# Rework of the attention output projection (slot tags, banks and step plan), with interleaved second-half transposes in the FFN, a log-step prefix sum in the forget gates, and scheduling hints

A Trainium2 kernel in Tile, reviewed for correctness before it was run.

## The reference

~~~python
import math
import jax, jax.numpy as jnp
from jax import lax
import numpy as np
D_MODEL = 1024
BATCH = 1
SEQ = 1024
DEPTH = 2
N_A_LAYERS = DEPTH // 2
N_B_LAYERS = DEPTH - N_A_LAYERS
A_HEADS = 8
A_HEAD_DIM = D_MODEL // A_HEADS // 2
B_HEADS = 16
B_HEAD_DIM = D_MODEL // B_HEADS
D_FF = 2816
CONV_WIDTH = 3
N_BUCKETS = 32
MAX_DISTANCE = 128
Q_BLOCK = 128
RMS_EPS = 1e-6
SUBLN_EPS = 1e-5
NEG_INF = -1e30
kernel_name = "yoco_diffattn_fox_convffn"
def rms_norm(x, gain, eps=RMS_EPS):
    xf = x.astype(jnp.float32)
    y = xf * lax.rsqrt(jnp.mean(xf * xf, axis=-1, keepdims=True) + eps)
    return (y * gain.astype(jnp.float32)).astype(x.dtype)
def t5_bucket(dist):
    max_exact = N_BUCKETS // 2
    d = jnp.maximum(dist, 0)
    log_ratio = jnp.log(jnp.maximum(d, 1).astype(jnp.float32) / max_exact) / math.log(MAX_DISTANCE / max_exact)
    large = jnp.minimum(max_exact + (log_ratio * (N_BUCKETS - max_exact)).astype(jnp.int32), N_BUCKETS - 1)
    return jnp.where(d < max_exact, d, large)
def lambda_init_fn(layer_idx):
    return 0.8 - 0.6 * math.exp(-0.3 * layer_idx)
def diff_attention(x, w_qkv, w_o, lam_q1, lam_k1, lam_q2, lam_k2, subln_g, rel_bias, lambda_init):
    B, S, _ = x.shape
    qkv = x @ w_qkv
    nq = 2 * A_HEADS * A_HEAD_DIM
    q, k, v = jnp.split(qkv, [nq, 2 * nq], axis=-1)
    q = q.reshape(B, S, A_HEADS, 2, A_HEAD_DIM).astype(jnp.float32) * (A_HEAD_DIM ** -0.5)
    k = k.reshape(B, S, A_HEADS, 2, A_HEAD_DIM).astype(jnp.float32)
    v = v.reshape(B, S, A_HEADS, 2 * A_HEAD_DIM).astype(jnp.float32)
    lam = (jnp.exp(jnp.sum(lam_q1.astype(jnp.float32) * lam_k1.astype(jnp.float32)))
           - jnp.exp(jnp.sum(lam_q2.astype(jnp.float32) * lam_k2.astype(jnp.float32)))
           + lambda_init)
    outs = []
    for i in range(S // Q_BLOCK):
        q0 = i * Q_BLOCK
        k_end = q0 + Q_BLOCK
        dist = jnp.arange(q0, k_end)[:, None] - jnp.arange(k_end)[None, :]
        bias = jnp.moveaxis(rel_bias[t5_bucket(dist)].astype(jnp.float32), -1, 0)
        logits = jnp.einsum('bqhcd,bkhcd->bchqk', q[:, q0:k_end], k[:, :k_end]) + bias[None, None]
        logits = jnp.where(dist >= 0, logits, NEG_INF)
        p = jax.nn.softmax(logits, axis=-1)
        attn = p[:, 0] - lam * p[:, 1]
        outs.append(jnp.einsum('bhqk,bkhe->bqhe', attn, v[:, :k_end]))
    o = jnp.concatenate(outs, axis=1)
    o = rms_norm(o, subln_g, SUBLN_EPS) * (1.0 - lambda_init)
    return o.reshape(B, S, A_HEADS * 2 * A_HEAD_DIM).astype(x.dtype) @ w_o
def shared_kv(h, kv_norm, w_kvf, b_f):
    B, S, _ = h.shape
    kvf = rms_norm(h, kv_norm) @ w_kvf
    k, v, f_logit = jnp.split(kvf, [B_HEADS * B_HEAD_DIM, 2 * B_HEADS * B_HEAD_DIM], axis=-1)
    k = k.reshape(B, S, B_HEADS, B_HEAD_DIM).astype(jnp.float32)
    v = v.reshape(B, S, B_HEADS, B_HEAD_DIM).astype(jnp.float32)
    log_f = jax.nn.log_sigmoid(f_logit.astype(jnp.float32) + b_f.astype(jnp.float32))
    c = jnp.cumsum(log_f, axis=1)
    return k, v, jnp.transpose(c, (0, 2, 1))
def forgetting_attention(x, w_q, w_o, k, v, c):
    B, S, _ = x.shape
    q = (x @ w_q).reshape(B, S, B_HEADS, B_HEAD_DIM).astype(jnp.float32) * (B_HEAD_DIM ** -0.5)
    outs = []
    for i in range(S // Q_BLOCK):
        q0 = i * Q_BLOCK
        k_end = q0 + Q_BLOCK
        dist = jnp.arange(q0, k_end)[:, None] - jnp.arange(k_end)[None, :]
        decay = c[:, :, q0:k_end, None] - c[:, :, None, :k_end]
        logits = jnp.einsum('bqhd,bkhd->bhqk', q[:, q0:k_end], k[:, :k_end]) + decay
        logits = jnp.where(dist >= 0, logits, NEG_INF)
        p = jax.nn.softmax(logits, axis=-1)
        outs.append(jnp.einsum('bhqk,bkhd->bqhd', p, v[:, :k_end]))
    o = jnp.concatenate(outs, axis=1)
    return o.reshape(B, S, B_HEADS * B_HEAD_DIM).astype(x.dtype) @ w_o
def conv_ffn(x, w_in, conv_w, conv_b, w_out):
    u = x @ w_in
    u = lax.conv_general_dilated(u, conv_w[:, None, :].astype(u.dtype), window_strides=(1,),
                                 padding=[(CONV_WIDTH - 1, 0)],
                                 dimension_numbers=('NWC', 'WIO', 'NWC'),
                                 feature_group_count=2 * D_FF) + conv_b
    gate, val = jnp.split(u, 2, axis=-1)
    return (jax.nn.gelu(gate) * val) @ w_out
def setup_inputs(seed: int = 0) -> dict:
    key = jax.random.key(seed)
    ks = iter(jax.random.split(key, 32))
    nrm = lambda shape, s: jax.random.normal(next(ks), shape, jnp.float32) * s
    gain = lambda shape: 1.0 + nrm(shape, 0.05)
    D, F = D_MODEL, D_FF
    return {
        "x": nrm((BATCH, SEQ, D), 1.0),
        "rel_bias": nrm((N_BUCKETS, A_HEADS), 0.2),
        "a_norm_pre": gain((N_A_LAYERS, D)),
        "a_norm_post": gain((N_A_LAYERS, D)),
        "a_w_qkv": nrm((N_A_LAYERS, D, 3 * 2 * A_HEADS * A_HEAD_DIM), D ** -0.5),
        "a_lam_q1": nrm((N_A_LAYERS, A_HEAD_DIM), 0.1),
        "a_lam_k1": nrm((N_A_LAYERS, A_HEAD_DIM), 0.1),
        "a_lam_q2": nrm((N_A_LAYERS, A_HEAD_DIM), 0.1),
        "a_lam_k2": nrm((N_A_LAYERS, A_HEAD_DIM), 0.1),
        "a_subln": gain((N_A_LAYERS, 2 * A_HEAD_DIM)),
        "a_w_o": nrm((N_A_LAYERS, 2 * A_HEADS * A_HEAD_DIM, D), D ** -0.5),
        "kv_norm": gain((D,)),
        "w_kvf": jnp.concatenate([nrm((D, 2 * B_HEADS * B_HEAD_DIM), D ** -0.5),
                                  nrm((D, B_HEADS), 0.1 * D ** -0.5)], axis=-1),
        "b_f": 3.0 + nrm((B_HEADS,), 0.1),
        "b_norm_pre": gain((N_B_LAYERS, D)),
        "b_norm_post": gain((N_B_LAYERS, D)),
        "b_w_q": nrm((N_B_LAYERS, D, B_HEADS * B_HEAD_DIM), D ** -0.5),
        "b_w_o": nrm((N_B_LAYERS, B_HEADS * B_HEAD_DIM, D), D ** -0.5),
        "ffn_norm_pre": gain((DEPTH, D)),
        "ffn_norm_post": gain((DEPTH, D)),
        "ffn_w_in": nrm((DEPTH, D, 2 * F), D ** -0.5),
        "ffn_conv_w": nrm((DEPTH, CONV_WIDTH, 2 * F), CONV_WIDTH ** -0.5),
        "ffn_conv_b": nrm((DEPTH, 2 * F), 0.02),
        "ffn_w_out": nrm((DEPTH, F, D), F ** -0.5),
    }
def reference(x, rel_bias, a_norm_pre, a_norm_post, a_w_qkv, a_lam_q1, a_lam_k1, a_lam_q2, a_lam_k2,
              a_subln, a_w_o, kv_norm, w_kvf, b_f, b_norm_pre, b_norm_post, b_w_q, b_w_o,
              ffn_norm_pre, ffn_norm_post, ffn_w_in, ffn_conv_w, ffn_conv_b, ffn_w_out):
    h = x
    for l in range(DEPTH):
        if l < N_A_LAYERS:
            a = diff_attention(rms_norm(h, a_norm_pre[l]), a_w_qkv[l], a_w_o[l],
                               a_lam_q1[l], a_lam_k1[l], a_lam_q2[l], a_lam_k2[l],
                               a_subln[l], rel_bias, lambda_init_fn(l))
            h = h + rms_norm(a, a_norm_post[l])
        else:
            if l == N_A_LAYERS:
                k_sh, v_sh, c_sh = shared_kv(h, kv_norm, w_kvf, b_f)
            j = l - N_A_LAYERS
            a = forgetting_attention(rms_norm(h, b_norm_pre[j]), b_w_q[j], b_w_o[j], k_sh, v_sh, c_sh)
            h = h + rms_norm(a, b_norm_post[j])
        f = conv_ffn(rms_norm(h, ffn_norm_pre[l]), ffn_w_in[l], ffn_conv_w[l], ffn_conv_b[l], ffn_w_out[l])
        h = h + rms_norm(f, ffn_norm_post[l])
    return h
_drawn_inputs = setup_inputs
def setup_inputs(seed=0):
    import zlib
    import numpy as np
    out = dict(_drawn_inputs(seed))
    spreads = {}
    factors = {'a_lam_q1': 8.0, 'b_norm_pre': 3.897}
    for name, (base, spread) in spreads.items():
        noise = np.random.default_rng([zlib.crc32(name.encode()), seed]).standard_normal(out[name].shape)
        drawn = base * np.exp(spread * noise) if base else spread * noise
        out[name] = __import__('jax').numpy.asarray(drawn.astype(out[name].dtype))
    for name, factor in factors.items():
        out[name] = (out[name] * factor).astype(out[name].dtype)
    return out
~~~

## The kernel before

This version passed the check below.

Parts that the change does not touch are left out, as marked.

~~~python
import math
from contextlib import ExitStack
import concourse.bass as bass
import concourse.tile as tile
from concourse import mybir
from concourse._compat import with_exitstack
F32 = mybir.dt.float32
F32R = mybir.dt.float32r
BF16 = mybir.dt.bfloat16
AF = mybir.ActivationFunctionType
ALU = mybir.AluOpType
P = 128
D = 1024
S = 1024
NB = S // P
HALF = 512
HA = 8
HB = 16
FF = 2816
NJ = FF // P
EPS = 1e-6
SUB_EPS = 1e-5
LAM0 = 0.8 - 0.6 * math.exp(0.0)
PLAIN = 3
NBUF = {"x": 16, "wr": 2, "w": 8, "t": 28}
class Weights:
# ... lines 27 to 30 left out
    def load(self, n):
        while self.loaded < min(n, len(self.reqs)):
            ap, gain, shape = self.reqs[self.loaded][:3]
            size = shape[0] * shape[1]
            t = self.k.tile("wr", tag="wr")
# ... lines 36 to 51 left out
    def make(self, n):
        self.load(n)
        self.gained(min(n, len(self.reqs)))
        while self.split < min(n, len(self.reqs)):
# ... lines 56 to 63 left out
            hi, lo = (self.k.tile(n, F32R, tag="x" if len(shape) == 3 else "w") for n in ("wh", "wl"))
# ... lines 65 to 70 left out
            self.split += 1
    def next(self, ahead=0, far=2):
        i = self.used
        self.used += 1
# ... lines 75 to 78 left out
class Kernel:
    def __init__(self, tc, ctx, a, out):
        self.tc, self.nc, self.a, self.out = tc, tc.nc, a, out
        self.const = ctx.enter_context(tc.tile_pool(name="const", bufs=1))
        self.stat = ctx.enter_context(tc.tile_pool(name="stat", bufs=2))
        self.pools = {k: ctx.enter_context(tc.tile_pool(name=k, bufs=n)) for k, n in NBUF.items()}
        self.dram = ctx.enter_context(tc.tile_pool(name="dram", bufs=1, space=bass.MemoryType.DRAM))
        psum = ctx.enter_context(tc.tile_pool(name="ps", bufs=1, space=bass.MemoryType.PSUM))
        self.ps = psum.tile([P, 8 * HALF], F32, name="ps")
# ... lines 88 to 90 left out
    def tile(self, name, dt=F32, shape=None, tag="t"):
        self.n += 1
        shape = shape or [P, 4 * (256 + HB) if tag in ("w", "wr") else D]
        return self.pools[tag].tile(shape, dt, tag=tag, name=f"{name}{self.n}")
    def small(self, shape, name, dt=F32):
        return self.const.tile(shape, dt, name=name)
    def bank(self, b, n=HALF):
        return self.ps[:, b * HALF:b * HALF + n]
    def mbank(self, hold=False):
# ... lines 100 to 119 left out
    def setup_more(self):
# ... lines 121 to 125 left out
        lt = self.tile("lam")
        for i, n in enumerate(("lam_q1", "lam_k1", "lam_q2", "lam_k2")):
            nc.sync.dma_start(out=lt[:, i * 64:(i + 1) * 64], in_=a[n].to_broadcast([P, 64]))
        ls = self.stat.tile([P, 4], F32, tag="lam", name="lams")
# ... lines 130 to 140 left out
    def bias_table(self):
# ... lines 142 to 145 left out
        hotr = self.tile("hotr", F32R)
        nc.vector.tensor_copy(out=hotr[0:33, :384], in_=hot[0:33, :384])
        wide = [self.tile("rbw", F32R, [P, HA, P]) for _ in range(2)]
# ... lines 149 to 151 left out
        self.stages = [self.tile("stage") for _ in range(4)]
# ... lines 153 to 161 left out
    def bias_store(self):
        self.rep = self.dram.tile([P, HA * 384], F32, name="rep")
# ... lines 164 to 166 left out
    def strip(self, h):
        nc = self.nc
        t = self.tile("strip")
# ... lines 170 to 174 left out
    def rstd(self, out, ss, n, eps):
        nc = self.nc
        nc.gpsimd.tensor_scalar(out=out, in0=ss, scalar1=1.0 / n, scalar2=eps, op0=ALU.mult, op1=ALU.add)
        nc.gpsimd.tensor_tensor(out=out, in0=out, in1=self.mhalf[:, :out.shape[1]], op=ALU.pow)
    def square(self, src, ss, junk):
        return self.nc.scalar.activation(out=junk, in_=src, func=AF.Square, accum_out=ss)
    def transposes(self, xs, half, kcs, banks, gain):
        nc = self.nc
        for i, kc in enumerate(kcs):
# ... lines 184 to 191 left out
            if half == 0:
                if kc == 0:
                    self.xh, self.xl = [], []
                self.xh.append(self.tile("xh", F32R, tag=self.x_tag))
                self.xl.append(self.tile("xl", F32R, tag=self.x_tag))
# ... lines 197 to 207 left out
    def quarter(self, ps, half, kc, g):
# ... lines 209 to 212 left out
        if (half, k) not in self.xw:
            self.xw[half, k] = self.tile("xw", shape=[P, 2, HALF], tag="tx"[half])
        raw = self.xw[half, k][:, kc // 4]
        t = self.xq[kc, half] = self.tile("xq", F32R, [P, 2, HALF])
# ... lines 217 to 222 left out
    def load_post(self, gpost):
        g = self.tile("gpost")
        self.nc.sync.dma_start(out=g, in_=gpost.to_broadcast([P, D]))
        return g
    def sweep_source(self, n):
# ... lines 228 to 232 left out
        for jj in (j, j + 1):
            src = self.source(half, jj)
            s = self.tile("src", F32R, [P, 2, HALF])
            nc.scalar.copy(out=s[:, 0], in_=src)
            nc.vector.tensor_tensor(out=s[:, 1], in0=src, in1=s[:, 0], op=ALU.subtract)
            self.parts.append(s)
    def sweep(self, n, half, post, between=None):
        nc = self.nc
        for j in range(0, n, 2):
# ... lines 242 to 265 left out
    def make_post(self, gpost_ap, h_in, h_out, final):
        nc = self.nc
        g = self.load_post(gpost_ap)
        st = self.stat.tile([P, 8, 4], F32, tag="post", name="post")
# ... lines 270 to 272 left out
        def old(tb):
            if tb < NB and tb not in hold:
                t = self.tile("hold")
                nc.sync.dma_start(out=t, in_=h_in[tb * P:(tb + 1) * P, :])
                hold[tb] = t
        def end(ps):
            tb = NB - 1
            self.flush()
            f, h = self.tile("f"), hold.pop(tb)
            half = [slice(0, HALF), slice(HALF, D)]
            ss, r = st[:, tb, 2:4], st[:, tb, 1:2]
            junk = self.tile("junk")
            for i, c in enumerate(half):
                self.square(ps[:, c], ss[:, i:i + 1], junk[:, c])
                o = half[1 - i]
                nc.vector.tensor_tensor(out=f[:, o], in0=ps[:, o], in1=g[:, o], op=ALU.mult)
            nc.gpsimd.tensor_tensor(out=st[:, tb, 0:1], in0=ss[:, 0:1], in1=ss[:, 1:2], op=ALU.add)
            self.rstd(r, st[:, tb, 0:1], D, EPS)
            for c in half:
                nc.vector.scalar_tensor_tensor(
                    out=h[:, c], in0=f[:, c], scalar=r, in1=h[:, c], op0=ALU.mult, op1=ALU.add
                )
                nc.sync.dma_start(out=h_out[tb * P:(tb + 1) * P, c], in_=h[:, c])
        def post(tb, ps):
            if final and tb == NB - 1:
                return end(ps)
            f = self.tile("f")
# ... lines 300 to 302 left out
            old(tb)
            if final and tb == NB - 2:
                old(tb + 1)
            while len(self.later) > 1:
                self.pump()
            def second():
                h = hold.pop(tb)
                nc.vector.scalar_tensor_tensor(
                    out=h, in0=f, scalar=st[:, tb, 1:2], in1=h, op0=ALU.mult, op1=ALU.add
                )
                nc.sync.dma_start(out=h_out[tb * P:(tb + 1) * P, :], in_=h)
                if not final:
                    self.square(h, st[:, tb, 2:3], f)
                    self.rstd(st[:, tb, 3:4], st[:, tb, 2:3], D, EPS)
                    def third():
                        nc.vector.tensor_scalar(out=f, in0=h, scalar1=st[:, tb, 3:4], scalar2=None, op0=ALU.mult)
                        self.xs[tb] = f
                    self.later.append(third)
            self.later.append(second)
        return post
    def early(self, gain, t, banks=(0, 2, 4)):
        b0, b1, b2 = banks
        if t == 1:
            self.transposes([self.xs[i] for i in range(4)], 0, (0, 1), (b0, b0 + 1), gain)
        if t == 2:
            self.transposes([self.xs[i] for i in range(4)], 0, (2, 3), (b1, b1 + 1), gain)
        if t == 3:
            self.flush()
            self.transposes([self.xs[i] for i in range(4)], 0, (4, 5, 6, 7), (b2, b2 + 1, b0, b0 + 1), gain)
            self.second_half = lambda banks: self.transposes(
                [self.xs[i] for i in range(4, 8)], 1, range(8), banks, gain
            )
    def sweeps_begin(self, source, n, gpost, h_in, h_out, final):
        self.source, self.sourced, self.parts = source, 0, []
        self.sweep_post = self.make_post(gpost, h_in, h_out, final)
        self.sweep_source(n)
    def sweeps(self, n, gain, final):
        self.sweep(n, 0, self.sweep_post)
        self.x_tag = "x"
        self.sweep(n, 1, self.sweep_post, None if final else lambda t: self.early(gain, t))
        self.flush()
    def output_plan(self, gpost, h_in, h_out, gain, n, per):
        nc = self.nc
        self.todo = {}
        o = self.out_state = {"w": [], "raw": {}, "part": {}}
        def begin():
            self.mlast = [4, 5]
            o["post"] = self.make_post(gpost, h_in, h_out, False)
        def weight():
            o["w"].append(self.w.next(far=1))
        at = lambda step, *f: self.todo.setdefault(step, []).extend(f)
        first = n - per
        at(first, begin)
        for k in range(8):
            at(first + k * per // 8, weight)
        for tb in range(4):
            at(first + per // 4, lambda tb=tb: self.out_load(tb, 0, 6))
        eng = nc.gpsimd if per == NB else nc.vector
        at(first + 3 * per // 8, lambda: self.out_split(0, 0, 6, eng))
        for j in range(6):
            at(first + (3 + j) * per // 8, lambda j=j: self.out_mm(0, j, j + 1))
        at(n - 2, *[lambda tb=tb: self.out_load(tb, 6, 7) for tb in range(4)])
        for tb in range(1, 4):
            at(n - 2 + tb, lambda tb=tb: self.out_split(tb, 0, 6, nc.gpsimd))
        at(n + 4, *[lambda tb=tb: self.out_split(tb, 6, 7, nc.vector) for tb in range(4)])
        at(n + 4, *[lambda tb=tb: self.out_mm(tb, 0, 6) for tb in range(1, 4)])
        at(n + 4, *[lambda tb=tb: self.out_mm(tb, 6, 7) for tb in range(4)])
    def out_load(self, tb, c0, c1):
        r = self.out_state["raw"]
        if tb not in r:
            r[tb] = self.tile("oraw", shape=[P, 7, P])
        self.nc.sync.dma_start(
            out=r[tb][:, c0:c1], in_=self.o_dram[c0:c1, :, tb * P:(tb + 1) * P].rearrange("h p t -> p h t")
        )
    def out_split(self, tb, c0, c1, eng):
        nc, s = self.nc, self.out_state
        if tb not in s["part"]:
            s["part"][tb] = tuple(self.tile("o" + n, F32R, [P, 8, P], tag="w") for n in "hl")
        oh, ol = s["part"][tb]
        src = self.o_last[:, tb * P:(tb + 1) * P].unsqueeze(1) if c0 == 7 else s["raw"][tb][:, c0:c1]
        nc.scalar.copy(out=oh[:, c0:c1], in_=src)
        eng.tensor_tensor(out=ol[:, c0:c1], in0=src, in1=oh[:, c0:c1], op=ALU.subtract)
    def out_mm(self, tb, j0, j1):
        nc, s = self.nc, self.out_state
        oh, ol = s["part"][tb]
        b = 2 * ((tb + 3) % 4)
        for j in range(j0, j1):
            wh, wl = s["w"][j]
            for i, (o, wt) in enumerate(((oh, wh), (oh, wl), (ol, wh))):
                for c in range(2):
                    nc.tensor.matmul(
                        self.bank(b + c), o[:, j], wt[:, 0, c * HALF:(c + 1) * HALF],
                        start=j == 0 and i == 0, stop=j == 7 and i == 2,
                    )
    def output_rest(self, gain):
        nc, s = self.nc, self.out_state
        self.x_tag = "t"
        for tb in range(NB):
            if tb + 4 < NB:
                self.out_load(tb + 4, 0, 7)
            if tb < 4:
                self.out_split(tb, 7, 8, nc.vector)
                self.out_mm(tb, 7, 8)
            else:
                self.out_split(tb, 0, 7, nc.vector)
                self.out_split(tb, 7, 8, nc.vector)
                self.out_mm(tb, 0, 8)
            s["raw"].pop(tb)
            s["part"].pop(tb)
            if tb == 5:
                self.w.make(self.w.used + 2)
            s["post"](tb, self.ps[:, 2 * ((tb + 3) % 4) * HALF:2 * ((tb + 3) % 4) * HALF + D])
            if tb > 4:
                self.early(gain, tb - 4, (6, 0, 2))
        self.mlast = [6, 7]
    def ffn(self, l, gpost, h_in, h_out, gain, final):
        nc = self.nc
        if l == 0:
            self.conv = self.small([P, 2 * NJ, 4], "conv")
        conv = self.conv
        nc.sync.dma_start(out=conv, in_=self.a["conv"][l])
        g_dram = self.dram.tile([2, NJ, P, HALF], F32, name=f"g{l}")
        w_t = {}
        t_c = {}
        def weights(j):
            if j == NJ:
                self.w.make(self.w.used + 2)
            if j < NJ and j not in w_t:
                w_t[j] = [self.w.next(far=1), self.w.next(far=2)]
                if j >= PLAIN:
                    w_t[j] = sums(*w_t[j])
        def split(raw, tag, eng=None):
            hi, lo = (self.tile(n, F32R, [P, raw.shape[1], P], tag=tag) for n in ("sh", "sl"))
            nc.scalar.copy(out=hi, in_=raw)
            (eng or nc.vector).tensor_tensor(out=lo, in0=raw, in1=hi, op=ALU.subtract)
            return hi, lo
        def sums(g, v):
            a11, a12, a21, a22 = g[:, 0:4], g[:, 4:8], v[:, 0:4], v[:, 4:8]
            s12, s34 = (self.tile("ws", shape=[P, 8, P]) for _ in range(2))
            s1, s2, s3, s4 = s12[:, 0:4], s12[:, 4:8], s34[:, 0:4], s34[:, 4:8]
            op = nc.gpsimd.tensor_tensor
            op(out=s1, in0=a21, in1=a22, op=ALU.add)
            op(out=s2, in0=s1, in1=a11, op=ALU.subtract)
            op(out=s3, in0=a11, in1=a21, op=ALU.subtract)
            op(out=s4, in0=a12, in1=s2, op=ALU.subtract)
            gp = split(g, "w")
            vt = self.tile("vt", F32R, [P, 2, 4, P], tag="w")
            nc.scalar.copy(out=vt[:, 0], in_=a22)
            nc.vector.tensor_tensor(out=vt[:, 1], in0=a22, in1=vt[:, 0], op=ALU.subtract)
            p12, p34 = split(s12, "t"), split(s34, "t", nc.gpsimd)
            lower = lambda p: [t[:, 0:4] for t in p]
            upper = lambda p: [t[:, 4:8] for t in p]
            return {
                "a11": lower(gp), "a12": upper(gp), "a22": [vt[:, 0], vt[:, 1]],
                1: lower(p12), 2: upper(p12), 3: lower(p34), 4: upper(p34),
            }
        def token_sums(k):
            w0, w1 = self.xw[0, k], self.xw[1, k]
            b11, b21, b12, b22 = w0[:, 0], w0[:, 1], w1[:, 0], w1[:, 1]
            t12, t34 = (self.tile("tw", shape=[P, 2, HALF]) for _ in range(2))
            t1, t2, t3, t4 = t12[:, 0], t12[:, 1], t34[:, 0], t34[:, 1]
            op = (nc.gpsimd if k % 2 == 0 else nc.vector).tensor_tensor
            op(out=t1, in0=b12, in1=b11, op=ALU.subtract)
            op(out=t2, in0=b22, in1=t1, op=ALU.subtract)
            op(out=t3, in0=b22, in1=b12, op=ALU.subtract)
            op(out=t4, in0=b21, in1=t2, op=ALU.subtract)
            for n, t, eng in ((1, t12, nc.vector), (3, t34, nc.gpsimd)):
                hi, lo = (self.tile(x, F32R, [P, 2, HALF], tag="x") for x in ("th", "tl"))
                nc.scalar.copy(out=hi, in_=t)
                eng.tensor_tensor(out=lo, in0=t, in1=hi, op=ALU.subtract)
                for i in range(2):
                    t_c[n + i, k] = (hi[:, i], lo[:, i])
        def products(j, v, half):
            wh, wl = w_t[j][v]
            b = 4 * (j % 2) + 2 * v + half
            for kc in range(8):
                x = self.xq[kc, half]
                for i, (w, n) in enumerate(((wh, 0), (wh, 1), (wl, 0))):
                    nc.tensor.matmul(
                        self.bank(b), w[:, kc], x[:, n], start=kc == 0 and i == 0, stop=kc == 7 and i == 2
                    )
        def winograd(j):
            base = 4 * (j % 2)
            c11, c12, c21, c22 = (self.bank(base + i) for i in range(4))
            a = w_t[j]
            e = self.tile("e", shape=[P, 2, HALF])
            f = self.tile("f", shape=[P, 2, HALF])
            b = lambda half, k0: [(self.xq[k0 + k, half][:, 0], self.xq[k0 + k, half][:, 1]) for k in range(4)]
            t = lambda n: [t_c[n, k] for k in range(4)]
            def part(o, w, x, start):
                for k in range(4):
                    for i, (wi, xi) in enumerate(((0, 0), (0, 1), (1, 0))):
                        nc.tensor.matmul(
                            o, w[wi][:, k], x[k][xi], start=start and k == 0 and i == 0, stop=k == 3 and i == 2,
                            skip_group_check=not start,
                        )
            add = lambda out, x, y: nc.vector.tensor_tensor(out=out, in0=x, in1=y, op=ALU.add)
            part(c11, a["a11"], b(0, 0), True)
            nc.scalar.copy(out=e[:, 0], in_=c11)
            part(c22, a[2], t(2), True)
            add(f[:, 0], c22, e[:, 0])
            part(c11, a["a12"], b(0, 4), False)
            part(c22, a[3], t(3), False)
            add(f[:, 1], c22, e[:, 0])
            part(c12, a[1], t(1), True)
            add(c22, c12, f[:, 1])
            part(c21, a["a22"], t(4), True)
            add(c21, c21, f[:, 1])
            part(c12, a[4], b(1, 4), False)
            add(c12, c12, f[:, 0])
            act(j, 1)
            act(j, 0)
        g_t = {}
        def act(j, v):
            ps = self.ps[:, (4 * (j % 2) + 2 * v) * HALF:(4 * (j % 2) + 2 * v) * HALF + S]
            cw = conv[:, 2 * j + v]
            y = self.tile("y")
            nc.scalar.activation(out=y, in_=ps, func=AF.Identity, scale=cw[:, 2:3], bias=cw[:, 3:4])
            for k in (1, 2):
                nc.vector.scalar_tensor_tensor(
                    out=y[:, k:], in0=ps[:, :S - k], scalar=cw[:, 2 - k:3 - k], in1=y[:, k:], op0=ALU.mult, op1=ALU.add
                )
            if v == 0:
                nc.scalar.activation(out=y, in_=y, func=AF.Gelu_apprx_tanh)
            if j not in g_t:
                g_t[j] = y
            else:
                g = g_t.pop(j)
                nc.vector.tensor_tensor(out=g, in0=g, in1=y, op=ALU.mult)
                nc.sync.dma_start(
                    out=g_dram[:, j].rearrange("h p c -> p h c"), in_=g.rearrange("p (h c) -> p h c", h=2)
                )
        loaded = {}
        def source(half, j):
            for jj in (j - j % 2, j - j % 2 + 2, j - j % 2 + 4):
                k = (half, jj) if jj < NJ else (half + 1, jj - NJ)
                if k[0] < 2 and k not in loaded:
                    loaded[k] = self.tile("g", shape=[P, 2, HALF])
                    nc.sync.dma_start(
                        out=loaded[k], in_=g_dram[k[0], k[1]:k[1] + 2].rearrange("j p c -> p j c")
                    )
            t = loaded[half, j - j % 2]
            return t[:, j % 2]
        weights(0)
        weights(1)
        for j in (0, 1):
            for v in (0, 1):
                products(j, v, 0)
        self.second_half((1, 3, 5, 7))
        for j in range(NJ):
            if j > 0:
                weights(j + 1)
            if j == NJ - 1:
                self.sweeps_begin(source, NJ, gpost, h_in, h_out, final)
            if j < 2:
                for k in (2 * j, 2 * j + 1):
                    token_sums(k)
            if j == 2:
# ... lines 561 to 573 left out
        self.xq = None
        self.sweeps(NJ, gain, final)
    def qk_pieces(self, unit):
        nc = self.nc
        made = {}
        self.units[unit] = made
        def piece(which, half, part):
            if half == 0 and part == 0:
                made["w" + which] = self.w.next()
            if half == 1 and part == 0:
                self.w.coming()
            if part == 0:
                made["bank"] = self.mbank(True)
            wh, wl = made["w" + which]
            b = made["bank"]
            c = slice(half * HALF, (half + 1) * HALF)
            for kc in range(4 * part, 4 * part + 4):
                for i, (w, x) in enumerate(((wh, self.xh), (wh, self.xl), (wl, self.xh))):
                    nc.tensor.matmul(
                        self.bank(b), w[:, kc], x[kc][:, c], start=kc == 0 and i == 0, stop=kc == 7 and i == 2
# ... lines 594 to 598 left out
            if half == 0 and which == "q":
                made["QS"] = [self.tile("qs", F32R) for _ in range(2)]
            elif half == 0:
                made["KH"] = [self.tile("kh", F32R) for _ in range(2)]
                made["KL"] = self.tile("kl", F32R)
# ... lines 604 to 632 left out
    def v_pieces(self, pair, layer_b):
# ... lines 634 to 638 left out
        def piece(tb):
            if tb == 0:
                made["w"] = [self.w.next(), self.w.next()]
                made["V"] = [self.tile("v", F32R) for _ in range(4)]
                if gates:
                    made["f"] = self.tile("f", shape=[P, NB, HB])
# ... lines 645 to 647 left out
            if even or gates:
                made["bank"] = self.mbank(True)
            b = made["bank"]
            o = self.bank(b, width) if even or gates else self.ps[:, b * HALF + 256:b * HALF + 512]
            for kc in range(8):
                wh, wl = made["w"][kc // 4]
                for i, (w, x) in enumerate(((wh, self.xh), (wl, self.xh), (wh, self.xl))):
                    nc.tensor.matmul(
                        o, x[kc][:, tb * P:(tb + 1) * P], w[:, kc % 4],
                        start=kc == 0 and i == 0, stop=kc == 7 and i == 2,
                    )
            if even and not gates:
                return
            self.held = None
            self.used_bank(b)
            if layer_b:
                v = made["V"][tb // 2].rearrange("p (h s d) -> p h s d", h=8, s=2)
                src = self.bank(b).rearrange("p (h d) -> p h d", h=8)
                if gates:
                    v, src = v[:, 4 * (tb % 2):4 * (tb % 2) + 4], src[:, :4]
                nc.scalar.copy(out=v[:, :, 0], in_=src)
                nc.vector.tensor_tensor(out=v[:, :, 1], in0=src, in1=v[:, :, 0], op=ALU.subtract)
                if gates:
                    nc.vector.tensor_copy(out=made["f"][:, tb], in_=o[:, 256:])
            else:
                s = slice(((tb - 1) % 4) * 256, ((tb - 1) % 4) * 256 + 512)
                hi, lo = made["V"][tb // 4][:, s], made["V"][2 + tb // 4][:, s]
                nc.scalar.copy(out=hi, in_=self.bank(b))
                nc.vector.tensor_tensor(out=lo, in0=self.bank(b), in1=hi, op=ALU.subtract)
            if tb == 7:
                made.pop("w")
                if gates:
                    self.forget_gates(made.pop("f"))
        return [lambda tb=tb: piece(tb) for tb in range(NB)]
    def sbank(self, i):
        n = 1 if i < 4 else 2
        b = self.sring + self.sring % n
        self.sring = (b + n) % 4
        return b % 4
    def scores(self, made, c, i, b, qz):
        nc = self.nc
        w = P * (i + 1)
        first = min(512, max(256, w)) if w != 640 else 384
        start = b * HALF + (HALF - first if w > HALF else 0)
        for n0, n1 in ((0, first), (first, w)) if w > HALF else ((0, first),):
            o = self.ps[:, start + n0:start + n1]
            q = slice(i * P, (i + 1) * P)
            nc.tensor.matmul(o, made["QS"][c][:, q], made["KH"][c][:, n0:n1], start=True, stop=False)
            nc.tensor.matmul(o, qz, made["KL"][:, n0:n1], start=False, stop=True)
        return self.ps[:, start:start + w]
    def alone(self, made, c, i, tile, clear):
        op = self.nc.gpsimd
        up, other = (slice(x * 64, x * 64 + 64) for x in (c, 1 - c))
        if clear:
            op.tensor_scalar(
                out=tile[other], in0=self.ident[other], scalar1=0.0, scalar2=1.0, op0=ALU.mult, op1=ALU.mult
            )
        op.tensor_copy(out=tile[up], in_=made["QS"][c][up, i * P:(i + 1) * P])
    def softmax(self, s, t, other, w, mn, l):
        nc = self.nc
        self.latest = nc.vector.tensor_tensor_reduce(
            out=t[:, :w], in0=s, in1=other, scale=1.0, scalar=3e38, op0=ALU.add, op1=ALU.min, accum_out=mn
        )
        nc.scalar.activation(out=t[:, :w], in_=t[:, :w], func=AF.Exp, scale=-1.0, bias=mn, accum_out=l)
    def turn(self, p, i, pt):
        nc = self.nc
        col = (i % 2) * P
        for j0 in range(0, i + 1, 4):
            n = min(4, i + 1 - j0)
            self.trot = (self.trot + 1) % 2
            b = 4 + self.trot
            for j in range(n):
                nc.tensor.transpose(
                    self.ps[:, b * HALF + j * P:b * HALF + (j + 1) * P], p[:, (j0 + j) * P:(j0 + j + 1) * P], self.ident
                )
            sg = j0 // 4
            if (0, sg) not in pt:
                pt[0, sg] = self.tile("pth", F32R, [P, 4, 256])
                pt[1, sg] = self.tile("ptl", F32R, [P, 4, 256])
# ... lines 727 to 759 left out
    def plan(self, n_steps, start, layer_b):
# ... lines 761 to 782 left out
        made = {}
        def emit(step):
            for u, v, i in out.get(step, []):
                if (u, v) not in made:
# ... lines 787 to 827 left out
    def attention_a(self, h1):
# ... lines 829 to 831 left out
        self.o_dram = self.dram.tile([HA, P, S], F32, name="o_a")
        self.r_dram = self.dram.tile([HA, S], F32, name="r_a")
# ... lines 834 to 840 left out
    def a_front(self, n):
# ... lines 842 to 847 left out
        if i == 0:
            self.state[u] = {"st": self.stat.tile([P, 6, 8], F32, tag="sta", name="sta"), "strip": self.strips.pop(u), "p": {}}
# ... lines 850 to 854 left out
        for c in range(2):
            sc = self.scores(self.units[u], c, i, self.sbank(i), self.qz[c])
            t = self.tile("p")
# ... lines 858 to 883 left out
    def a_pv(self, n):
# ... lines 885 to 888 left out
        if g == 0:
            s["o"] = self.tile("o")
            s["sq"] = self.tile("sq")
# ... lines 892 to 907 left out
    def a_norm(self, u):
# ... lines 909 to 912 left out
        for t in range(NB):
            nc.tensor.matmul(self.ps[:, b * HALF + t:b * HALF + t + 1], sq[:, t * P:(t + 1) * P], self.ones, start=True, stop=True)
        nc.vector.scalar_tensor_tensor(
            out=st[:, 2], in0=st[:, 0], scalar=SUB_EPS, in1=st[:, 0], op0=ALU.mult, op1=ALU.mult
        )
        nc.vector.scalar_tensor_tensor(
            out=st[:, 2], in0=self.bank(b, NB), scalar=1.0 / P, in1=st[:, 2], op0=ALU.mult, op1=ALU.add
        )
        nc.gpsimd.tensor_tensor(out=st[:, 3], in0=st[:, 2], in1=self.mhalf, op=ALU.pow)
        self.row(st[:, 3], self.r_dram[u:u + 1, :])
        made = {}
        def fetch():
            r = made["r"] = self.tile("r")
            with self.tc.issue_after(self.loading.ins):
                nc.sync.dma_start(out=r, in_=self.r_dram[u:u + 1, :].to_broadcast([P, S]))
        def scale():
            r = made["r"]
            o = s.pop("o")
            with self.tc.issue_after(self.latest.ins):
                nc.vector.scalar_tensor_tensor(out=o, in0=o, scalar=self.subg, in1=r, op0=ALU.mult, op1=ALU.mult)
            if u == HA - 1:
                self.o_last = o
            else:
                nc.sync.dma_start(out=self.o_dram[u], in_=o)
            self.state.pop(u)
        if u < HA - 2:
            self.after(2, fetch)
            self.after(4, scale)
        else:
            fetch()
            self.after(2, scale)
    def forget_gates(self, f):
        nc, a = self.nc, self.a
        n = NB * HB
        t = self.tile("fg", shape=[P, 8, n])
        z, e, u, l, q, c, bf = (t[:, i] for i in range(7))
        tri = self.tile("tri")
        nc.sync.dma_start(out=tri[:, :256], in_=a["tri"])
        nc.sync.dma_start(out=bf[:, :HB], in_=a["b_f"].to_broadcast([P, HB]))
        by = lambda x: x.rearrange("p (t h) -> p t h", h=HB)
        nc.vector.tensor_tensor(out=by(z), in0=f, in1=bf[:, :HB].unsqueeze(1).to_broadcast([P, NB, HB]), op=ALU.add)
        nc.vector.scalar_tensor_tensor(out=e, in0=z, scalar=-1.0, in1=z, op0=ALU.mult, op1=ALU.max)
        nc.scalar.activation(out=e, in_=e, func=AF.Exp, scale=-1.0)
        nc.vector.tensor_scalar(out=u, in0=e, scalar1=1.0, scalar2=None, op0=ALU.add)
        nc.scalar.activation(out=l, in_=u, func=AF.Ln)
        nc.vector.scalar_tensor_tensor(out=e, in0=u, scalar=-1.0, in1=e, op0=ALU.add, op1=ALU.subtract)
        nc.vector.reciprocal(out=u, in_=u)
        nc.vector.tensor_tensor(out=e, in0=e, in1=u, op=ALU.mult)
        nc.vector.tensor_tensor(out=l, in0=e, in1=l, op=ALU.subtract)
        nc.vector.scalar_tensor_tensor(out=l, in0=z, scalar=0.0, in1=l, op0=ALU.min, op1=ALU.add)
        nc.vector.memset(q[:, :HB], 0.0)
        for tb in range(1, NB):
            nc.vector.tensor_tensor(
                out=q[:, tb * HB:(tb + 1) * HB], in0=q[:, (tb - 1) * HB:tb * HB], in1=l[:, (tb - 1) * HB:tb * HB],
                op=ALU.add,
            )
        self.gates_later = lambda: self.gates_sum(t, tri)
    def gates_sum(self, t, tri):
        nc = self.nc
        z, e, u, l, q, c, bf = (t[:, i] for i in range(7))
        o = self.bank(4, P)
        nc.tensor.matmul(o, l, tri[:, 0:P], start=True, stop=False)
        nc.tensor.matmul(o, q, tri[:, P:2 * P], start=False, stop=True)
        nc.vector.tensor_copy(out=c, in_=o)
        self.c_dram = self.dram.tile([HB, S], F32, name="c")
        nc.sync.dma_start(out=self.c_dram.rearrange("h (t p) -> t h p", p=P), in_=c)
    def crow(self, h):
        t = self.tile("crow")
        self.nc.sync.dma_start(out=t, in_=self.c_dram[h:h + 1, :].to_broadcast([P, S]))
        self.causal(t, NB - 1)
        return t
    def attention_b(self, h2, h3):
# ... lines 985 to 987 left out
        self.o_dram = self.dram.tile([HB // 2, P, S], F32, name="o_b")
        self.r_dram = self.dram.tile([HB, S], F32, name="r_b")
# ... lines 990 to 992 left out
        self.state = {}
        self.output_plan(a["b_norm_post"], h2, h3, 2, HB * NB, 2 * NB)
        self.go(HB * NB, 2, True, self.b_front, self.b_turn, self.b_pv)
    def b_front(self, n):
        if n >= HB * NB:
            return
        h, i = self.block(n)
        u, c = divmod(h, 2)
        w = P * (i + 1)
        if i == NB - 1:
            if c == 0:
                self.state[u] = {"p": {}}
            self.state[u]["st", c] = self.stat.tile([P, 3, 8], F32, tag="stb", name="stb")
            self.state[u]["crow"] = self.crows.pop(h)
        if i == 3 and h + 1 < HB:
            self.crows[h + 1] = self.crow(h + 1)
        s = self.state[u]
        st = s["st", c]
        t = self.tile("p")
# ... lines 1012 to 1032 left out
    def b_pv(self, n):
# ... lines 1034 to 1038 left out
        if g == 3 and c == 0:
            s["o"] = self.tile("o")
# ... lines 1041 to 1051 left out
        t = self.tile("lo")
# ... lines 1053 to 1063 left out
    def b_scale(self, u):
        nc = self.nc
        r = self.tile("r")
# ... lines 1067 to 1079 left out
    def requests(self):
# ... lines 1081 to 1084 left out
        def qk(w, base, u, gain_q, gain_k):
            r.append((w["q"][u], gain_q, whole))
            r.append((w["k"][u], gain_k, whole))
        def v(t, p, gain):
            for c in range(2):
                g = None if gain is None else gain[:, 4 * c:4 * c + 4]
# ... lines 1091 to 1105 left out
        def out(w, shared):
            for j in range(8):
                r.append((w[j], None, (1, D, 1 if shared and j % 2 == 0 else 0)))
        def ffn(l):
            for j in range(NJ):
                for g in range(2):
                    r.append((a["ffn_in"][l, 2 * j + g], None, whole) + (("raw",) if j >= PLAIN else ()))
            for _ in range(2):
                for j in range(NJ):
                    r.append((a["ffn_out"][l, j], None, (1, D)))
        attention(a["a_q"], a["a_k"], a["a_v"], None, None, None)
        out(a["a_o"], False)
# ... lines 1118 to 1122 left out
    def first(self):
        nc, a = self.nc, self.a
        st = self.stat.tile([P, 8, 4], F32, tag="post", name="first")
        self.xs = {}
        self.x_tag = "x"
        self.w = Weights(self, self.requests())
        raw = {}
        def load(tb):
            raw[tb] = self.tile("xraw")
            return nc.sync.dma_start(out=raw[tb], in_=a["x"][tb * P:(tb + 1) * P, :])
        def norm(tbs):
            for tb in tbs:
                last = self.square(raw[tb], st[:, tb, 0:1], self.tile("junk"))
                self.rstd(st[:, tb, 1:2], st[:, tb, 0:1], D, EPS)
            for tb in tbs:
                t = raw[tb]
                self.scaled = nc.vector.tensor_scalar(out=t, in0=t, scalar1=st[:, tb, 1:2], scalar2=None, op0=ALU.mult)
                self.xs[tb] = t
            return last
        self.rb = self.tile("rb")
        self.hot = self.tile("hot")
        nc.sync.dma_start(out=self.hot[0:33, :384], in_=a["onehot"])
        nc.sync.dma_start(out=self.rb[0:32, :HA], in_=a["rel_bias"])
        for tb in range(4):
            load(tb)
        nc.sync.dma_start(out=self.ident, in_=a["ident"])
        nc.sync.dma_start(out=self.gain, in_=a["gains"])
        self.w.load(2)
        with self.tc.high_priority(1000):
            self.bias_table()
        self.squared = norm(range(4))
        for tb in range(4, 8):
            self.loaded = load(tb)
        with self.tc.issue_after(self.loaded.ins):
            self.bias_store()
        self.transposes([self.xs[i] for i in range(4)], 0, range(8), (0, 1, 2, 3, 4, 5), 0)
        def second(banks):
            self.transposes([self.xs[i] for i in range(4, 8)], 1, range(8), banks, 0)
        self.norm_second = lambda: norm(range(4, 8))
        self.second_half = second
    def run(self):
        a = self.a
        self.setup()
        self.first()
        h1 = self.dram.tile([S, D], F32, name="h1")
        h2 = self.dram.tile([S, D], F32, name="h2")
        h3 = self.dram.tile([S, D], F32, name="h3")
# ... lines 1170 to 1225 left out
def kernel(**inputs):
# ... lines 1227 to 1234 left out
    for name, a in laid.items():
        arrays[f"in_{name}_dram"] = a
        args[name] = nc.dram_tensor(f"in_{name}_dram", a.shape, _mybir.dt.from_np(a.dtype), kind="ExternalInput").ap()
    out = nc.dram_tensor("out_0_dram", (1024, 1024), _mybir.dt.float32, kind="ExternalOutput").ap()
# ... lines 1239 to 1243 left out
~~~

## The change

The change starts more of the output projection while the last attention unit is still running. For token blocks 0 to 3, heads 0 to 5 are multiplied early through one PSUM bank and parked in SBUF, so only the last two head chunks remain after attention ends. Blocks 4 and 5 get seven of their eight chunks before the final head is scaled. Smaller edits interleave the second-half transposes with the first FFN products, replace the serial seven-add block prefix in the forget gates by three shifted adds, and raise the priority of a few latency-critical instructions.

~~~diff
--- before.py
+++ after.py
@@ -326,12 +326,12 @@
             self.transposes([self.xs[i] for i in range(4)], 0, (0, 1), (b0, b0 + 1), gain)
         if t == 2:
             self.transposes([self.xs[i] for i in range(4)], 0, (2, 3), (b1, b1 + 1), gain)
         if t == 3:
+            self.transposes([self.xs[i] for i in range(4)], 0, (4, 5, 6, 7), (b2, b2 + 1, b0, b0 + 1), gain)
             self.flush()
-            self.transposes([self.xs[i] for i in range(4)], 0, (4, 5, 6, 7), (b2, b2 + 1, b0, b0 + 1), gain)
-            self.second_half = lambda banks: self.transposes(
-                [self.xs[i] for i in range(4, 8)], 1, range(8), banks, gain
+            self.second_half = lambda banks, kcs=range(8): self.transposes(
+                [self.xs[i] for i in range(4, 8)], 1, kcs, banks, gain
             )
     def sweeps_begin(self, source, n, gpost, h_in, h_out, final):
         self.source, self.sourced, self.parts = source, 0, []
         self.sweep_post = self.make_post(gpost, h_in, h_out, final)
@@ -341,80 +341,122 @@
         self.x_tag = "x"
         self.sweep(n, 1, self.sweep_post, None if final else lambda t: self.early(gain, t))
         self.flush()
     def output_plan(self, gpost, h_in, h_out, gain, n, per):
-        nc = self.nc
         self.todo = {}
-        o = self.out_state = {"w": [], "raw": {}, "part": {}}
+        o = self.out_state = {"w": [], "raw": {}, "part": {}, "sum": {}}
         def begin():
-            self.mlast = [4, 5]
+            self.mlast = [6]
             o["post"] = self.make_post(gpost, h_in, h_out, False)
         def weight():
-            o["w"].append(self.w.next(far=1))
+            o["w"].append(self.w.next(far=2))
         at = lambda step, *f: self.todo.setdefault(step, []).extend(f)
         first = n - per
+        wide = per == NB
+        eng = self.nc.gpsimd if wide else self.nc.vector
+        step = lambda b, x: first + (x if wide else b)
         at(first, begin)
-        for k in range(8):
-            at(first + k * per // 8, weight)
         for tb in range(4):
-            at(first + per // 4, lambda tb=tb: self.out_load(tb, 0, 6))
-        eng = nc.gpsimd if per == NB else nc.vector
-        at(first + 3 * per // 8, lambda: self.out_split(0, 0, 6, eng))
-        for j in range(6):
-            at(first + (3 + j) * per // 8, lambda j=j: self.out_mm(0, j, j + 1))
-        at(n - 2, *[lambda tb=tb: self.out_load(tb, 6, 7) for tb in range(4)])
-        for tb in range(1, 4):
-            at(n - 2 + tb, lambda tb=tb: self.out_split(tb, 0, 6, nc.gpsimd))
-        at(n + 4, *[lambda tb=tb: self.out_split(tb, 6, 7, nc.vector) for tb in range(4)])
-        at(n + 4, *[lambda tb=tb: self.out_mm(tb, 0, 6) for tb in range(1, 4)])
-        at(n + 4, *[lambda tb=tb: self.out_mm(tb, 6, 7) for tb in range(4)])
-    def out_load(self, tb, c0, c1):
-        r = self.out_state["raw"]
-        if tb not in r:
-            r[tb] = self.tile("oraw", shape=[P, 7, P])
+            at(step(0, 1), lambda tb=tb: self.out_load(tb, 6, "x"))
+        for j, b, x in ((0, 0, 0), (1, 1, 0), (2, 2, 1), (3, 3, 1), (4, 4, 2), (5, 5, 2), (6, 9, 5), (7, 13, 7)):
+            at(step(b, x), weight)
+        for tb, b, x in ((0, 2, 2), (1, 6, 3), (2, 9, 5), (3, 12, 6)):
+            at(step(b, x), lambda tb=tb: self.out_split(tb, 6, eng))
+        for i in range(16):
+            at(step(4 + i, 3 + i // 2), lambda i=i: self.out_part(i // 4, i // 2 % 2, i % 2))
+        at(n - 1 if wide else n - 4, self.out_load_last)
+        for tb in (4, 5):
+            at(n if wide else n - 2, lambda tb=tb: self.out_load(tb, 7, "t"))
+        at(n + 4, lambda: self.out_split_last(0))
+        for tb in (4, 5):
+            at(n + 4, lambda tb=tb: self.out_split(tb, 7, self.nc.vector))
+            at(n + 4, lambda tb=tb: self.out_mm(tb, 0, 7))
+    def out_load(self, tb, n, tag):
+        r = self.out_state["raw"][tb] = self.tile("oraw", shape=[P, n, P], tag=tag)
         self.nc.sync.dma_start(
-            out=r[tb][:, c0:c1], in_=self.o_dram[c0:c1, :, tb * P:(tb + 1) * P].rearrange("h p t -> p h t")
+            out=r, in_=self.o_dram[0:n, :, tb * P:(tb + 1) * P].rearrange("h p t -> p h t")
         )
-    def out_split(self, tb, c0, c1, eng):
+    def out_split(self, tb, n, eng):
         nc, s = self.nc, self.out_state
-        if tb not in s["part"]:
-            s["part"][tb] = tuple(self.tile("o" + n, F32R, [P, 8, P], tag="w") for n in "hl")
-        oh, ol = s["part"][tb]
-        src = self.o_last[:, tb * P:(tb + 1) * P].unsqueeze(1) if c0 == 7 else s["raw"][tb][:, c0:c1]
-        nc.scalar.copy(out=oh[:, c0:c1], in_=src)
-        eng.tensor_tensor(out=ol[:, c0:c1], in0=src, in1=oh[:, c0:c1], op=ALU.subtract)
-    def out_mm(self, tb, j0, j1):
+        src = s["raw"].pop(tb)
+        oh, ol = s["part"][tb] = tuple(self.tile("o" + x, F32R, [P, 8, P], tag="w") for x in "hl")
+        nc.scalar.copy(out=oh[:, :n], in_=src)
+        eng.tensor_tensor(out=ol[:, :n], in0=src, in1=oh[:, :n], op=ALU.subtract)
+    def out_split_one(self, tb):
+        nc = self.nc
+        oh, ol = self.out_state["part"][tb]
+        src = self.o_last[:, tb * P:(tb + 1) * P]
+        nc.scalar.copy(out=oh[:, 7], in_=src)
+        nc.vector.tensor_tensor(out=ol[:, 7], in0=src, in1=oh[:, 7], op=ALU.subtract)
+    def out_load_last(self):
+        r = self.out_state["raw6"] = self.tile("oraw6", shape=[P, HALF])
+        self.nc.sync.dma_start(out=r, in_=self.o_dram[6, :, 0:HALF])
+    def out_split_last(self, i):
+        nc, s = self.nc, self.out_state
+        if i == 0:
+            s["late"] = tuple(self.tile("o" + x, F32R, [P, 2, HALF], tag="w") for x in "hl")
+        oh, ol = s["late"]
+        src = s.pop("raw6") if i == 0 else self.o_last[:, 0:HALF]
+        nc.scalar.copy(out=oh[:, i], in_=src)
+        nc.vector.tensor_tensor(out=ol[:, i], in0=src, in1=oh[:, i], op=ALU.subtract)
+    def out_products(self, bank, o, j, c, start, stop):
+        wh, wl = self.out_state["w"][j]
+        oh, ol = o
+        for i, (x, wt) in enumerate(((oh, wh), (oh, wl), (ol, wh))):
+            self.nc.tensor.matmul(
+                self.bank(bank), x, wt[:, 0, c * HALF:(c + 1) * HALF], start=start and i == 0, stop=stop and i == 2
+            )
+    def out_part(self, tb, c, third):
         nc, s = self.nc, self.out_state
         oh, ol = s["part"][tb]
-        b = 2 * ((tb + 3) % 4)
+        for j in range(3 * third, 3 * third + 3):
+            self.out_products(7, (oh[:, j], ol[:, j]), j, c, j == 0, j == 5)
+        if third == 0:
+            return
+        if c == 0:
+            s["sum"][tb] = self.tile("osum")
+        nc.scalar.copy(out=s["sum"][tb][:, c * HALF:(c + 1) * HALF], in_=self.bank(7))
+        if c == 1:
+            s["part"].pop(tb)
+    def out_bank(self, tb):
+        return (6, 4, 6, 4, 0, 2, 6, 4)[tb]
+    def out_mm(self, tb, j0, j1):
+        oh, ol = self.out_state["part"][tb]
         for j in range(j0, j1):
-            wh, wl = s["w"][j]
-            for i, (o, wt) in enumerate(((oh, wh), (oh, wl), (ol, wh))):
-                for c in range(2):
-                    nc.tensor.matmul(
-                        self.bank(b + c), o[:, j], wt[:, 0, c * HALF:(c + 1) * HALF],
-                        start=j == 0 and i == 0, stop=j == 7 and i == 2,
-                    )
+            for c in range(2):
+                self.out_products(self.out_bank(tb) + c, (oh[:, j], ol[:, j]), j, c, j == 0, j == 7)
     def output_rest(self, gain):
         nc, s = self.nc, self.out_state
         self.x_tag = "t"
+        self.out_split_last(1)
         for tb in range(NB):
-            if tb + 4 < NB:
-                self.out_load(tb + 4, 0, 7)
+            b = self.out_bank(tb)
+            ps = self.ps[:, b * HALF:b * HALF + D]
+            if tb in (2, 3):
+                self.out_load(tb + 4, 7, "t")
             if tb < 4:
-                self.out_split(tb, 7, 8, nc.vector)
+                oh, ol = s["late"]
+                t = slice(tb * P, (tb + 1) * P)
+                for j in (6, 7):
+                    for c in range(2):
+                        self.out_products(b + c, (oh[:, j - 6, t], ol[:, j - 6, t]), j, c, j == 6, j == 7)
+                o = s["sum"].pop(tb)
+                nc.vector.tensor_tensor(out=o, in0=ps, in1=o, op=ALU.add)
+                ps = o
+            else:
+                if tb > 5:
+                    self.out_split(tb, 7, nc.vector)
+                    self.out_mm(tb, 0, 7)
+                self.out_split_one(tb)
                 self.out_mm(tb, 7, 8)
-            else:
-                self.out_split(tb, 0, 7, nc.vector)
-                self.out_split(tb, 7, 8, nc.vector)
-                self.out_mm(tb, 0, 8)
-            s["raw"].pop(tb)
-            s["part"].pop(tb)
+                s["part"].pop(tb)
+            if tb == 3:
+                s.pop("late")
             if tb == 5:
                 self.w.make(self.w.used + 2)
-            s["post"](tb, self.ps[:, 2 * ((tb + 3) % 4) * HALF:2 * ((tb + 3) % 4) * HALF + D])
+            s["post"](tb, ps)
             if tb > 4:
-                self.early(gain, tb - 4, (6, 0, 2))
+                self.early(gain, tb - 4, (0, 2, 6))
         self.mlast = [6, 7]
     def ffn(self, l, gpost, h_in, h_out, gain, final):
         nc = self.nc
         if l == 0:
@@ -497,9 +539,10 @@
                             skip_group_check=not start,
                         )
             add = lambda out, x, y: nc.vector.tensor_tensor(out=out, in0=x, in1=y, op=ALU.add)
             part(c11, a["a11"], b(0, 0), True)
-            nc.scalar.copy(out=e[:, 0], in_=c11)
+            with self.tc.high_priority(100):
+                nc.scalar.copy(out=e[:, 0], in_=c11)
             part(c22, a[2], t(2), True)
             add(f[:, 0], c22, e[:, 0])
             part(c11, a["a12"], b(0, 4), False)
             part(c22, a[3], t(3), False)
@@ -547,9 +590,10 @@
         weights(1)
         for j in (0, 1):
             for v in (0, 1):
                 products(j, v, 0)
-        self.second_half((1, 3, 5, 7))
+                k = 2 * j + v
+                self.second_half(((1, 3), (5, 7))[v], (2 * k, 2 * k + 1))
         for j in range(NJ):
             if j > 0:
                 weights(j + 1)
             if j == NJ - 1:
@@ -676,9 +720,10 @@
                 nc.vector.tensor_tensor(out=lo, in0=self.bank(b), in1=hi, op=ALU.subtract)
             if tb == 7:
                 made.pop("w")
                 if gates:
-                    self.forget_gates(made.pop("f"))
+                    with self.tc.high_priority(400):
+                        self.forget_gates(made.pop("f"))
         return [lambda tb=tb: piece(tb) for tb in range(NB)]
     def sbank(self, i):
         n = 1 if i < 4 else 2
         b = self.sring + self.sring % n
@@ -946,8 +991,9 @@
         n = NB * HB
         t = self.tile("fg", shape=[P, 8, n])
         z, e, u, l, q, c, bf = (t[:, i] for i in range(7))
         tri = self.tile("tri")
+        nc.gpsimd.memset(tri[:, 256:], 0.0)
         nc.sync.dma_start(out=tri[:, :256], in_=a["tri"])
         nc.sync.dma_start(out=bf[:, :HB], in_=a["b_f"].to_broadcast([P, HB]))
         by = lambda x: x.rearrange("p (t h) -> p t h", h=HB)
         nc.vector.tensor_tensor(out=by(z), in0=f, in1=bf[:, :HB].unsqueeze(1).to_broadcast([P, NB, HB]), op=ALU.add)
@@ -959,14 +1005,16 @@
         nc.vector.reciprocal(out=u, in_=u)
         nc.vector.tensor_tensor(out=e, in0=e, in1=u, op=ALU.mult)
         nc.vector.tensor_tensor(out=l, in0=e, in1=l, op=ALU.subtract)
         nc.vector.scalar_tensor_tensor(out=l, in0=z, scalar=0.0, in1=l, op0=ALU.min, op1=ALU.add)
-        nc.vector.memset(q[:, :HB], 0.0)
-        for tb in range(1, NB):
-            nc.vector.tensor_tensor(
-                out=q[:, tb * HB:(tb + 1) * HB], in0=q[:, (tb - 1) * HB:tb * HB], in1=l[:, (tb - 1) * HB:tb * HB],
-                op=ALU.add,
-            )
+        a0, a1, a2 = (tri[:, 256 + 256 * k:512 + 256 * k] for k in range(3))
+        z0 = 64
+        nc.vector.tensor_copy(out=a0[:, z0 + HB:z0 + n], in_=l[:, :n - HB])
+        nc.vector.tensor_tensor(out=a1[:, z0:z0 + n], in0=a0[:, z0:z0 + n], in1=a0[:, z0 - HB:z0 - HB + n], op=ALU.add)
+        nc.vector.tensor_tensor(
+            out=a2[:, z0:z0 + n], in0=a1[:, z0:z0 + n], in1=a1[:, z0 - 2 * HB:z0 - 2 * HB + n], op=ALU.add
+        )
+        nc.vector.tensor_tensor(out=q, in0=a2[:, z0:z0 + n], in1=a2[:, z0 - 4 * HB:z0 - 4 * HB + n], op=ALU.add)
         self.gates_later = lambda: self.gates_sum(t, tri)
     def gates_sum(self, t, tri):
         nc = self.nc
         z, e, u, l, q, c, bf = (t[:, i] for i in range(7))
@@ -1142,11 +1190,11 @@
         self.rb = self.tile("rb")
         self.hot = self.tile("hot")
         nc.sync.dma_start(out=self.hot[0:33, :384], in_=a["onehot"])
         nc.sync.dma_start(out=self.rb[0:32, :HA], in_=a["rel_bias"])
+        nc.sync.dma_start(out=self.ident, in_=a["ident"])
         for tb in range(4):
             load(tb)
-        nc.sync.dma_start(out=self.ident, in_=a["ident"])
         nc.sync.dma_start(out=self.gain, in_=a["gains"])
         self.w.load(2)
         with self.tc.high_priority(1000):
             self.bias_table()
~~~

## The check

The check is the build for the chip, then a run in the instruction-level simulator with its race detector on. The run must end, and the outputs must be finite and agree with the reference within bounds. The ways it can end:

A. it passes
B. a data race: two accesses to the same memory (SBUF, PSUM or DRAM) that nothing orders, a PSUM bank conflict among them
C. a semaphore race: a wait that different increments can meet, or an increment or clear that is not ordered with a wait and can change what the wait sees
D. deadlock or hang: instructions wait on each other for ever, whether the build finds the cycle, the simulator stops, or the run times out
E. NaN or inf turns up in an output or on the way
F. wrong values: finite, but they differ from the reference by more than the check allows
G. a read of memory that was never written or still holds another tile's data, or an access out of bounds
H. the build refuses the kernel: no space, an operand or instruction that the hardware rules do not allow, or a check of the builder such as low-precision accumulation
I. the chip stops the program with an error

## The review, before the run

**PSUM bank 7.** `self.mlast = [6]` leaves bank 7 to `out_part`. Scores use banks 0–3 (`sbank`) and `turn` uses 4 and 5. Each (tb, c) opens with `j == 0`, closes with `j == 5`, and is copied to `osum` before the next start. One 512-column group fills the bank, so no second start clears its written-bits, the hazard the Trainium skill's "PSUM — Partial Sum Buffer" page describes. The body of `mbank` is not shown. A single-entry list is safe if nothing is held in the last unit; the previous version already replaced the list at the same step.

**Banks in the tail.** `out_bank` is (6,4,6,4,0,2,6,4). Blocks 4 and 5 open banks 0–3 at `n + 4`, when `b_front` already returns for `n >= HB * NB`, and close with `j == 7`. Nothing else uses 0–3 in between. The `early` calls write 0,1 after `post(5)`, 2,3 after `post(6)`, and 6,7,0,1 after `post(7)`. Each reader is emitted before the next writer, and Tile orders them.

**Tag "x", 16 slots.**
- Layer A: weights 0–1 take 4, four raws 8, weights 2–5 reach 16. Splits 0 and 1 free two, weight 6 returns to 16, splits 2 and 3 free two, weight 7 ends at 16.
- Layer B: the count reaches 15 at weight 5, 14 after split 1, 16 at weight 6, 14 after splits 2 and 3, and 16 at weight 7.

It fits exactly.

**Tag "w", 8 slots.** At most three split pairs are live in A. At `n + 4`, `late` plus blocks 4 and 5 make 6. From tb 5, `make(used + 2)` takes 4, and blocks 6 and 7 take 2 each, giving 8.

**Tag "t", 28 slots.** The new tail tiles are four `osum`, `raw6` and two raws, 7 against 4 before. The last unit has no next-unit QS/KH/KL (5 tiles) and no next V (4). At tb 7 the visible tiles are about 23: six `xs`, two f/h pairs, four `xw`, eight `xq` and `gpost`.

**Weights before use.** A wide step 3 needs weights 0–5, which are requested by step 2. In B, part 1 at step 5 needs weight 5 in the same step, and the weights are registered first.

**DRAM readiness.** In A, `scale(6)` had to precede the old load at n−2 = 62, so `a_norm(5)` comes by step 52. Its scale then lands by 56, before the new load at 57. In B, chunk 6 moves from n−2 to n−4, twelve steps after unit 6 ends. Part of `b_scale` is hidden. This load deserves the least trust.

**Sum for blocks 0–3.** Heads 0–5 are in `osum`; 6 and 7 come from `late`, started at `j == 6`. The in-place add has one PSUM and one SBUF input. `post` then receives an SBUF tile, a legal input to the square and the multiply. Chunk 7 of each wide split is written by `out_split_one` before `out_mm(tb, 7, 8)`. Unwritten columns of six-chunk splits are never read.

**Forget gates.** The memset covers columns 256–1023 and the DMA 0–255, so `tri` is fully written. `a0[80:192]` holds l shifted one block, and `a0[48:80]` is zero. The adds shift 16, 32 and 64 columns. The lowest read is `a2[0:128]`, whose first 64 are zero. The result is the exclusive block prefix over 8 blocks, and all 128 columns of `q` are written. Both inputs of each add start at partition 0, so the quadrant rule on the skill's "VectorE: DVE Perf Modes" page is met.

**Transposes.** In the FFN, k = 0..3 covers kc 0–7 once, in odd banks, while first-half products use even ones. `xs[4..7]` are all set once `flush` in `early` has run. Moving the `t == 3` transposes before `flush` is safe, because `xs[0..3]` already exist at `t == 1`. Other callers keep the `range(8)` default.

**Priorities and DMA order.** `high_priority` keeps data dependencies; the `c11` copy still precedes the accumulating rewrite. Loading `ident` earlier changes no reader.

Chances: A 81%, B 2%, C 1%, D 5%, E 1%, F 3%, G 4%, H 3%, I 0%.

Forecast: A

## The result

The version passed the check. It also gave the right result on a Trainium2 chip.

## Which parts matter

Each of these was run through the same check:

- the change without its part at lines 345 to 416 (from `nc = self.nc`) of the kernel before: passed the check
- the change without its part at lines 950 to 950 (from `nc.sync.dma_start(out=tri[:, :256], in_=a["tri"])`) of the kernel before: read memory that it had not written, or went out of bounds ("RuntimeError: Attempt to read data for sbuf tensor tri1114_10355 (id: 1142) accessed memory that's potentially conflicting with /   - src1048_9640 (line 94, id: 1076)")
- the change without its part at lines 963 to 1148 (from `nc.vector.memset(q[:, :HB], 0.0)`) of the kernel before: passed the check

## Why

**Padding in the forget gates.** This is the one place where a run shows a line to be necessary. `tri` and the sweep's `src` are both created with the default tag `"t"`, so `tri` can land on bytes that `src` used. The DMA writes only `tri[:, :256]`. The three work areas `a0`, `a1`, `a2` are columns 256–511, 512–767 and 768–1023 of the same tile.

With `z0 = 64` and `HB = 16`, the shifted adds read below what the earlier steps write:

- the first reads `a0` from column 48, while the copy fills only `a0[80:192]`;
- the second reads `a1` from column 32, while the first add fills `a1[64:192]`;
- the third reads `a2` from column 0, while the second add fills `a2[64:192]`.

Every one of those pads must exist and be zero. `nc.gpsimd.memset(tri[:, 256:], 0.0)` supplies them. With that line left out, the run stopped with "Attempt to read data for sbuf tensor tri1114_10355" on memory potentially conflicting with `src1048_9640`. The message does not name the instruction. In code order, the first read of an unwritten pad is the first add.

With the shifted adds left out, and the serial sum back, the check passed. That same run also undid the move of the `ident` load. The memset is therefore needed by the new adds, and the old sum did without it.

**The sum itself.** `a0` holds l one block late. The adds shift by 1, 2 and 4 blocks, so `q` at block t holds l of blocks t−1 back to t−8, zeros included. For t up to 7 that is exactly the exclusive prefix. A shift of `3 * HB` in place of `4 * HB` would count one block twice (not run).

**Bank 7.** `out_part` starts a group only at `j == 0`, ends it at `j == 5`, and copies it to `osum` before the next start in code order. Tile orders the copy against the next matmul. The last of the 16 parts falls at step 66 in layer A and 131 in layer B, before `n + 4` (68 and 132). Leaving bank 7 in `mlast` could have mixed another group into it (not run; `mbank` is not printed).

**Open groups in banks 0–3.** Blocks 4 and 5 start at `n + 4` and close with chunk 7 in `output_rest`. Blocks 0–3 use banks 4–7 in between. `early(gain, tb - 4, (0, 2, 6))` reuses banks 0 and 1 only after `post` of block 4, and 2 and 3 only after `post` of block 5. Keeping the old order (6, 0, 2) would put the first transposes, after block 5, into banks 6 and 7, which block 6 takes next (not run).

**Slots of tag "x".** The eight weights fill all 16 slots. The raws also live there, so weight 6 takes the slots that splits 0 and 1 free, and weight 7 those that splits 2 and 3 free. Counted by step, the peak is exactly 16 in both layers, assuming nothing else holds a slot.

**What the runs do not settle.** The check passed with the whole projection rework left out, so nothing else depends on it. Its own correctness rests on the full version passing, with the race detector on. No run isolates the `"x"` count, the earlier loads from `o_dram`, the interleaved transposes or the priority hints.

## On a chip

A simulator pass does not by itself show how concurrent PSUM accesses behave on silicon, where the Trainium skill's "PSUM — Partial Sum Buffer" page says a collision raises an error and can corrupt data, and a wrongly cleared accumulation group gives wrong numbers with no error. Here the version was also run on a Trainium2 chip and gave the right result. That closes the question for the run made; nothing shown covers other inputs.

## The review in hindsight

The forecast was right. For the gates, the deciding step was "The memset covers columns 256–1023 and the DMA 0–255, so `tri` is fully written", followed by the lowest columns that the reads of `a0` and `a2` reach. The run without the memset confirms that this line carries the new sum. The review named the zero pads of `a0` and `a2` but not `a1[32:64]`, which the same memset covers.

There are two real gaps. It said that in layer B "chunk 6 moves from n−2 to n−4" but not that the loads of chunks 0–5 also move, from step 116 to step 112. Those come 16 steps after unit 5 ends, more than the 12 it counted for chunk 6, so the conclusion stands.

Its count for tag `"t"` was "about 23" of 28 at the last block, an estimate that does not close the question by itself. The pass shows that the 28 slots were enough, not that the count was right.

## What to carry to other kernels

When a serial sum becomes shifted adds over padded work areas, find the lowest and highest column that each add reads and check that earlier writes cover the whole range between them, with zeros in the pads. In a tile from a shared tag, a pad that nobody writes may still belong to an earlier tile: here the check failed without the one memset. An initialising line that looks like tidying should be traced to its readers before it is judged dispensable.
